# A change to a kernel

A Trainium2 kernel in Tile. Each change is traced through the code before it is run; then its result is given, and at the end why.

## The inputs

From the reference program:

~~~python
D_MODEL = 1024
BATCH = 1
SEQ = 4096
DEPTH = 1
MIX_WIDTH = D_MODEL
CONV_WIDTH = MIX_WIDTH // 2
ATTN_HEADS = 8
HEAD_DIM = (MIX_WIDTH - CONV_WIDTH) // ATTN_HEADS
ATTN_WIDTH = ATTN_HEADS * HEAD_DIM
CONV_K = 3
DILATED_CONFIGS = ((128, 1), (512, 4), (2048, 16))
Q_BLOCK = 128
NUM_BUCKETS = 32
MAX_DISTANCE = 1024
EPS = 1e-6
NEG = -1e30
kernel_name = "hybrid_shortconv_dilated_attn_block"
_drawn_inputs = setup_inputs
def setup_inputs(seed: int = 0) -> dict:
    key = jax.random.key(seed)
    ks = jax.random.split(key, 9)
    proj_cols = 4 * CONV_WIDTH + 4 * ATTN_WIDTH
    x = jax.random.normal(ks[0], (BATCH, SEQ, D_MODEL), jnp.float32)
    norm_w = 1.0 + 0.05 * jax.random.normal(ks[1], (D_MODEL,), jnp.float32)
    w_in = jax.random.normal(ks[2], (D_MODEL, proj_cols), jnp.float32) * D_MODEL ** -0.5
    conv_w = jax.random.normal(ks[3], (CONV_K, CONV_WIDTH), jnp.float32) * CONV_K ** -0.5
    conv_b = 0.01 * jax.random.normal(ks[4], (CONV_WIDTH,), jnp.float32)
    q_norm_w = 1.0 + 0.05 * jax.random.normal(ks[5], (HEAD_DIM,), jnp.float32)
    k_norm_w = 1.0 + 0.05 * jax.random.normal(ks[6], (HEAD_DIM,), jnp.float32)
    rel_bias = 0.5 * jax.random.normal(ks[7], (NUM_BUCKETS, ATTN_HEADS), jnp.float32)
    w_out = jax.random.normal(ks[8], (MIX_WIDTH, D_MODEL), jnp.float32) * MIX_WIDTH ** -0.5
    return {"x": x, "norm_w": norm_w, "w_in": w_in, "conv_w": conv_w, "conv_b": conv_b,
            "q_norm_w": q_norm_w, "k_norm_w": k_norm_w, "rel_bias": rel_bias, "w_out": w_out}
def setup_inputs(seed=0):
    import zlib
    import numpy as np
    out = dict(_drawn_inputs(seed))
    spreads = {}
    factors = {'conv_b': 8.0, 'q_norm_w': 8.0, 'k_norm_w': 8.0, 'rel_bias': 3.227}
    for name, (base, spread) in spreads.items():
        noise = np.random.default_rng([zlib.crc32(name.encode()), seed]).standard_normal(out[name].shape)
        drawn = base * np.exp(spread * noise) if base else spread * noise
        out[name] = __import__('jax').numpy.asarray(drawn.astype(out[name].dtype))
    for name, factor in factors.items():
        out[name] = (out[name] * factor).astype(out[name].dtype)
    return out
~~~

## The kernel

This version passes the check below.

~~~python
import math
from contextlib import ExitStack
import concourse.bass as bass
import concourse.tile as tile
from concourse import mybir
from concourse._compat import with_exitstack
import concourse._compat as _compat
def _warn_once_fixed(msg, *args, **kwargs):
    kwargs.pop("level", None)
_compat.warn_once_per_call_stack = _warn_once_fixed
_compat.log.warn_once_per_call_stack = _warn_once_fixed
F32 = mybir.dt.float32
F32R = mybir.dt.float32r
F16 = mybir.dt.float16
I32 = mybir.dt.int32
AF = mybir.ActivationFunctionType
OP = mybir.AluOpType
AX = mybir.AxisListType
PSUM = bass.MemoryType.PSUM
DRAM = bass.MemoryType.DRAM
S = 4096
D = 1024
WC = 4 * D
H = 8
DH = 64
KT = D // 128
NT = S // 128
DILS = (1, 4, 16)
HALF = 64
NBK = 32
EPS = 1e-6
RW = 2 * (DH + 2)
P_SCALE = 16384.0
V_SCALE = 1024.0
QK_SCALE = 1024.0
BIG = 3.0e38
VEC = 383
AHEAD = 8
F1 = 17
JOIN0 = (2, 3)
WO = (10, 1)
def dap(t, off, dims):
    return bass.AP(tensor=t.tensor, offset=t.offset + off, ap=[list(d) for d in dims])
@with_exitstack
def tile_hybrid_block(
    ctx: ExitStack,
    tc: tile.TileContext,
    x: bass.AP,
    norm_w: bass.AP,
    w_in: bass.AP,
    conv_w: bass.AP,
    conv_b: bass.AP,
    q_norm_w: bass.AP,
    k_norm_w: bass.AP,
    rel_bias: bass.AP,
    w_out: bass.AP,
    onehot: bass.AP,
    out: bass.AP,
):
    nc = tc.nc
    ctx.enter_context(tc.manual_schedule())
    xf = x.rearrange("b s d -> (b s) d")
    of = out.rearrange("b s d -> (b s) d")
    dram = ctx.enter_context(tc.tile_pool(name="dram", bufs=1, space=DRAM))
    hT_d = [dram.tile([128, KT, 256], F32, name=f"hT{c}") for c in range(16)]
    q_d = dram.tile([S, H, 128], F16, name="q_d")
    k_d = dram.tile([S, H, 192], F16, name="k_d")
    v_d = dram.tile([S, H, 128], F16, name="v_d")
    sz_d = dram.tile([S, 512], F32, name="sz_d")
    y_d = dram.tile([4, 128, S], F32, name="y_d")
    o_d0 = [dram.tile([S // 4, 4, RW], F32, name=f"o_d0_{i}") for i in range(4)]
    o_d = [None] + [dram.tile([S, 4, RW], F32, name=f"o_d{g}") for g in (1, 2)]
    def o_rows(g, t):
        rows = o_d[g][t * 128:(t + 1) * 128] if g else o_d0[t // 8][t % 8 * 128:(t % 8 + 1) * 128]
        return rows.rearrange("p a e -> p (a e)")
    vec_d = dram.tile([H, 3, VEC], F32, name="vec_d")
    bv_d = dram.tile([H, 3, 128, VEC], F32, name="bv_d")
    consts = ctx.enter_context(tc.tile_pool(name="consts", bufs=1))
    wpool = ctx.enter_context(tc.tile_pool(name="wpool", bufs=1))
    stage = [None]
    def bank(n, shape, dt=F32):
        return ps.tile(shape, dt, name=f"bank{n % 8}")
    identf = consts.tile([128, 128], F32, name="identf")
    ident16 = consts.tile([128, 128], F16, name="ident16")
    alpha = consts.tile([128, 1], F32, name="alpha")
    cvec = consts.tile([128, DH], F32, name="cvec")
    cw = consts.tile([128, 4, 4], F32, name="cw")
    wh = [wpool.tile([128, 512], F32R, name=f"wh{i}") for i in range(16)]
    wl = [wpool.tile([128, 512], F32R, name=f"wl{i}") for i in range(16)]
    hbh, hbl = [None, None], [None, None]
    def h_tiles(i):
        hbh[i] = wpool.tile([128, KT, 256], F32R, name=f"hbh{i}")
        hbl[i] = wpool.tile([128, KT, 256], F32R, name=f"hbl{i}")
    h_tiles(0)
    def split(hi, lo, src, hi_eng, lo_eng):
        if len(hi.shape) == 3 and len(src.shape) == 2:
            src = src.rearrange("p (a b) -> p a b", a=hi.shape[1])
        if hi_eng is nc.scalar:
            nc.scalar.activation(hi, src, AF.Copy)
        else:
            hi_eng.tensor_copy(hi, src)
        lo_eng.tensor_tensor(lo, src, hi.bitcast(F32), op=OP.subtract)
    def stage_in(src):
        st = stage[0].tile([128, 512], F32, name="wst")
        nc.sync.dma_start(st if len(src.ap) == 2 else st.rearrange("p (a b) -> p a b", a=src.ap[1][1]), src)
        return st
    def w_tasks(pieces, ahead=3):
        got = {}
        def dma(n):
            got[n] = stage_in(pieces[n][2])
        def spl(n):
            hi, lo, _, he, le = pieces[n]
            split(hi, lo, got.pop(n), he, le)
        tasks = [lambda n=n: dma(n) for n in range(ahead)]
        for n in range(len(pieces)):
            tasks.append(lambda n=n: spl(n))
            if n + ahead < len(pieces):
                tasks.append(lambda n=n: dma(n + ahead))
        return tasks
    def spaced(tasks, first, gap):
        out = tasks[:4] + [lambda: None] * first
        for n, task in enumerate(tasks[4:]):
            out.append(task)
            if n % 2 or n > 7:
                out += [lambda: None] * gap
        return out
    def run_tasks(tasks, n=None):
        for _ in range(len(tasks) if n is None else min(n, len(tasks))):
            tasks.pop(0)()
    def conv_w_pieces(sweep, g):
        pieces = []
        for kt in range(KT):
            src = dap(w_in, kt * 128 * WC + (2 * sweep + g) * 128, [[WC, 128], [512, 4], [1, 128]])
            pieces.append((wh[g * 8 + kt], wl[g * 8 + kt], src,
                           *((nc.scalar, nc.gpsimd if kt % 2 else nc.vector) if sweep == 0 else (nc.scalar if kt % 2 else nc.vector, nc.gpsimd))))
        return pieces
    def w_out_pieces(g):
        pieces = []
        for i in range(8 * g, 8 * g + 8):
            kt, j = i // 2, i % 2
            src = w_out[kt * 128:(kt + 1) * 128, j * 512:(j + 1) * 512]
            pieces.append((wh[i], wl[i], src, nc.scalar, nc.gpsimd if i % 2 else nc.vector))
        return pieces
    phA = ExitStack()
    stage[0] = phA.enter_context(tc.tile_pool(name="stageA", bufs=4))
    pa = phA.enter_context(tc.tile_pool(name="pa", bufs=1))
    ps = ctx.enter_context(tc.tile_pool(name="ps", bufs=1, space=PSUM))
    wh2 = [pa.tile([128, 512], F32R, name=f"wh2_{i}") for i in range(16)]
    wl2 = [pa.tile([128, 512], F32R, name=f"wl2_{i}") for i in range(16)]
    vinv = pa.tile([128, 512], F32, name="vinv")
    mhalf = pa.tile([128, H], F32, name="mhalf")
    nc.vector.memset(mhalf, -0.5)
    XT = {}
    def load_x(t):
        XT[t] = pa.tile([128, D], F32, name="xt", bufs=2)
        nc.sync.dma_start(XT[t], xf[t * 128:(t + 1) * 128, :])
    load_x(0)
    nwc = pa.tile([128, KT], F32, name="nwc")
    nc.sync.dma_start(nwc, dap(norm_w, 0, [[1, 128], [128, KT]]))
    load_x(1)
    jp = pa.tile([128, 128], I32, name="wk", bufs=3)
    nc.gpsimd.iota(jp, pattern=[[1, 128]], base=0, channel_multiplier=-1)
    nc.vector.tensor_scalar(identf, jp, 0.0, None, op0=OP.is_equal)
    nc.vector.tensor_copy(ident16, identf)
    ones = pa.tile([128, 128], F32R, name="ones")
    nc.vector.tensor_scalar(ones, jp, 0.0, 1.0, op0=OP.mult, op1=OP.add)
    def w_in_piece(cg, kt):
        return w_in[kt * 128:(kt + 1) * 128, cg * 512:(cg + 1) * 512]
    def rsqrt1(ss, n, scale, tag):
        ms = pa.tile([128, n], F32, name="rs_m" + tag, bufs=4)
        r0 = pa.tile([128, n], F32, name="rs_r" + tag, bufs=4)
        nc.vector.tensor_scalar(ms, ss, scale, EPS, op0=OP.mult, op1=OP.add)
        nc.gpsimd.tensor_tensor(r0, ms, mhalf[:, :n], op=OP.pow)
        return ms, r0
    def rsqrt2(rs, mul):
        ms, r0 = rs
        tt = pa.tile(ms.shape, F32, name=f"rs_t{ms.shape[1]}", bufs=2)
        nc.vector.tensor_tensor(tt, r0, r0, op=OP.mult)
        nc.vector.tensor_tensor(tt, tt, ms, op=OP.mult)
        nc.vector.tensor_scalar(tt, tt, -0.5 * mul, 1.5 * mul, op0=OP.mult, op1=OP.add)
        nc.vector.tensor_tensor(r0, r0, tt, op=OP.mult)
        return r0
    HT = {}
    RX = {}
    def stats1(t):
        sq = pa.tile([128, D], F16, name="xsq")
        ss = pa.tile([128, 1], F32, name="ssx", bufs=2)
        nc.scalar.activation(sq, XT[t], AF.Square, accum_out=ss)
        RX[t] = rsqrt1(ss, 1, 1.0 / D, "x")
    def stats2(t):
        nc.vector.tensor_scalar(XT[t], XT[t], rsqrt2(RX.pop(t), 1.0), None, op0=OP.mult)
    def x_transpose(t, b0=4, eng=nc.gpsimd):
        half = slice((t % 2) * 128, (t % 2) * 128 + 128)
        hi, lo = hbh[(t // 2) % 2][:, :, half], hbl[(t // 2) % 2][:, :, half]
        hs = []
        for g in range(2):
            p = bank(b0 + g, [128, 4, 128])
            h32 = pa.tile([128, 4, 128], F32, name="h32", bufs=3)
            for k in range(4):
                kt = 4 * g + k
                nc.tensor.transpose(p[:, k, :], XT[t][:, kt * 128:(kt + 1) * 128], identf)
            s = slice(4 * g, 4 * g + 4)
            nc.vector.tensor_tensor(h32, p, nwc[:, s, None].to_broadcast([128, 4, 128]), op=OP.mult)
            hs.append((h32, s))
        for h32, s in hs:
            nc.scalar.activation(hi[:, s], h32, AF.Copy)
            eng.tensor_tensor(lo[:, s], h32, hi[:, s].bitcast(F32), op=OP.subtract)
            nc.sync.dma_start(hT_d[t // 2][:, s, half], h32)
        HT[t] = (hi, lo)
    def mm(ts, j, hi_w, lo_w, between=None, run=1):
        out = [bank(j + n, [128, 512]) for n in range(len(ts))]
        for k0 in range(0, KT, run):
            for n, (p, t) in enumerate(zip(out, ts)):
                hi, lo = HT[t]
                for kt in range(k0, k0 + run):
                    nc.tensor.matmul(p, hi[:, kt, :], hi_w[kt], start=kt == 0, stop=False)
                    nc.tensor.matmul(p, hi[:, kt, :], lo_w[kt], start=False, stop=False)
                    nc.tensor.matmul(p, lo[:, kt, :], hi_w[kt], start=False, stop=kt == KT - 1)
                    if n == len(ts) - 1:
                        for task in (between or {}).get(kt, ()):
                            task()
        return out
    Q16 = {}
    PQ = {}
    def post_qk1(t, which, p):
        sq = pa.tile([128, 512], F32, name="wk", bufs=3)
        nc.scalar.activation(sq, p, AF.Square)
        ss = pa.tile([128, H], F32, name="ssq", bufs=2)
        nc.vector.tensor_reduce(ss, sq.rearrange("p (h d) -> p h d", h=H), axis=AX.X, op=OP.add)
        PQ[t, which] = (p, rsqrt1(ss, H, 1.0 / DH, "q"))
    def post_qk2(t, which, buf=None):
        p, rs = PQ.pop((t, which))
        r = rsqrt2(rs, 1.0 if which == "q" else QK_SCALE)
        qn = pa.tile([128, H, DH], F32, name="wk", bufs=3)
        nc.vector.tensor_tensor(qn, p.rearrange("p (h d) -> p h d", h=H),
                                r[:, :, None].to_broadcast([128, H, DH]), op=OP.mult)
        if which == "q":
            nc.vector.tensor_tensor(qn, qn, cvec[:, None, :].to_broadcast([128, H, DH]), op=OP.mult)
        w = 128 if which == "q" else 192
        q16 = pa.tile([128, H, w], F16, name="h16" + (buf or which), bufs=1 if which == "q" else 2)
        nc.scalar.activation(q16[:, :, 0:DH], qn, AF.Copy)
        nc.vector.tensor_tensor(q16[:, :, DH:128], qn, q16[:, :, 0:DH], op=OP.subtract)
        if which == "k":
            nc.gpsimd.tensor_copy(q16[:, :, 128:192], q16[:, :, 0:DH])
        Q16[t, which] = q16
    def qk_store(t, which):
        nc.sync.dma_start((q_d if which == "q" else k_d)[t * 128:(t + 1) * 128], Q16.pop((t, which)))
    def post_v(t, p):
        v16 = pa.tile([128, H, 128], F16, name="h16v")
        v32 = pa.tile([128, 512], F32, name="wk", bufs=3)
        nc.vector.tensor_tensor(v32, p, vs, op=OP.mult)
        pv = v32.rearrange("p (h d) -> p h d", h=H)
        nc.scalar.activation(v16[:, :, 0:DH], pv, AF.Copy)
        nc.vector.tensor_tensor(v16[:, :, DH:128], pv, v16[:, :, 0:DH], op=OP.subtract)
        nc.sync.dma_start(v_d[t * 128:(t + 1) * 128], v16)
    def post_z(t, p):
        sz = pa.tile([128, 512], F32, name="wk", bufs=3)
        nc.scalar.activation(sz, p, AF.Tanh, scale=0.5)
        nc.vector.scalar_tensor_tensor(sz, sz, 1.0, p, op0=OP.add, op1=OP.mult)
        nc.gpsimd.tensor_tensor(sz, sz, vinv, op=OP.mult)
        nc.sync.dma_start(sz_d[t * 128:(t + 1) * 128], sz)
    vs = pa.tile([128, 512], F32, name="vs")
    def w_steps():
        W = ((4, wh[0:8], wl[0:8]), (5, wh[8:16], wl[8:16]), (6, wh2[0:8], wl2[0:8]), (7, wh2[8:16], wl2[8:16]))
        pieces = [(cg, kt, hi[kt], lo[kt]) for cg, hi, lo in W for kt in range(KT)]
        got = {}
        spare = [wpool.tile([128, 2048], F32, name=n) for n in ("hbh1", "hbl1")]
        def dma(n):
            if n >= len(pieces):
                return
            i = n % 12
            if i < 4:
                got[n] = stage_in(w_in_piece(*pieces[n][:2]))
            else:
                got[n] = spare[i // 4 - 1][:, (i % 4) * 512:(i % 4 + 1) * 512]
                nc.sync.dma_start(got[n], w_in_piece(*pieces[n][:2]))
        for n in range(AHEAD):
            dma(n)
        def step(n):
            cg, kt, hi, lo = pieces[n]
            raw = got.pop(n)
            if cg == 6:
                nc.scalar.activation(wh2[8 + kt], raw, AF.Abs, scale=nwc[:, kt:kt + 1])
            split(hi, lo, raw, nc.scalar, LO[n])
            dma(n + AHEAD)
        LO = [nc.gpsimd if n in (0, 1) or n > 8 and n % 3 == 2 else nc.vector for n in range(len(pieces))]
        return [lambda n=n: step(n) for n in range(len(pieces))]
    def v_sums():
        pcs = bank(7, [128, 512])
        for n in range(KT):
            nc.tensor.matmul(pcs, ones, wh2[8 + n], start=n == 0, stop=n == KT - 1)
        nc.vector.tensor_scalar(vinv, pcs, 1e-30, None, op0=OP.max)
    def v_scales():
        nc.vector.reciprocal(vs, vinv)
        nc.vector.tensor_scalar(vs, vs, V_SCALE, None, op0=OP.mult)
        nc.vector.tensor_scalar(vinv, vinv, 0.5 / (V_SCALE * P_SCALE), None, op0=OP.mult)
    rb = pa.tile([NBK + 1, H], F32, name="rb")
    ria = pa.tile([128, 1], F32, name="ria")
    OH = {}
    def bias_load(g):
        if g == 0:
            nc.vector.memset(rb, 1.0)
            nc.sync.dma_start(rb[0:NBK, :], rel_bias)
        OH[g] = pa.tile([128, 512], F32, name="wk", bufs=3)
        nc.sync.dma_start(OH[g][0:NBK + 1, 0:VEC], onehot[:, g, :])
    def bias_rows(g):
        if g == 0:
            nc.vector.reciprocal(ria, alpha)
        oh = OH.pop(g)
        bv = pa.tile([128, 512], F32, name="wk", bufs=3)
        p = bank(4, [128, 512])
        nc.tensor.matmul(p[0:H, 0:VEC], rb, oh[0:NBK + 1, 0:VEC], start=True, stop=True)
        nc.vector.tensor_scalar(bv[0:H, 0:VEC], p[0:H, 0:VEC], ria[0:H, :], BIG, op0=OP.mult, op1=OP.min)
        nc.sync.dma_start(vec_d[:, g, :], bv[0:H, 0:VEC])
    def bias_copies(g):
        nc.sync.dma_start(dap(bv_d, g * 128 * VEC, [[3 * 128 * VEC, H], [VEC, 128], [1, VEC]]),
                          dap(vec_d, g * VEC, [[3 * VEC, H], [0, 128], [1, VEC]]))
    def first_chunk_pieces():
        pieces = []
        for g in range(4):
            s = slice(2 * g, 2 * g + 2)
            pieces.append((hbh[0][:, s], hbl[0][:, s], hT_d[0][:, s], nc.scalar, nc.vector))
        return pieces
    def taps():
        for j in range(3):
            nc.sync.dma_start(cw[:, :, j], dap(conv_w, j * 512, [[1, 128], [128, 4]]))
        nc.sync.dma_start(cw[:, :, 3], dap(conv_b, 0, [[1, 128], [128, 4]]))
    def gains():
        nc.vector.scalar_tensor_tensor(cq[:, 2, :], cq[:, 0, :], -0.125, cq[:, 1, :], op0=OP.mult, op1=OP.mult)
        cab = pa.tile([128, DH], F32, name="cab")
        nc.vector.scalar_tensor_tensor(cab, cq[:, 2, :], -1.0, cq[:, 2, :], op0=OP.mult, op1=OP.max)
        cm = pa.tile([128, 2], F32, name="cm")
        nc.vector.tensor_reduce(cm[:, 0:1], cab, axis=AX.X, op=OP.max)
        nc.vector.tensor_scalar(cm[:, 0:1], cm[:, 0:1], 1e-30, None, op0=OP.max)
        nc.vector.tensor_scalar(alpha, cm[:, 0:1], 1.0 / (QK_SCALE * QK_SCALE), None, op0=OP.mult)
        nc.vector.reciprocal(cm[:, 1:2], cm[:, 0:1])
        nc.vector.tensor_scalar(cvec, cq[:, 2, :], cm[:, 1:2], QK_SCALE, op0=OP.mult, op1=OP.mult)
    WQ, WK, WV, WZ = (wh[0:8], wl[0:8]), (wh[8:16], wl[8:16]), (wh2[0:8], wl2[0:8]), (wh2[8:16], wl2[8:16])
    tw = w_steps()
    cq = pa.tile([128, 3, DH], F32, name="cq")
    nc.sync.dma_start(cq[:, 0, :], dap(q_norm_w, 0, [[0, 128], [1, DH]]))
    nc.sync.dma_start(cq[:, 1, :], dap(k_norm_w, 0, [[0, 128], [1, DH]]))
    step = lambda: run_tasks(tw, 1)
    stats1(0)
    stats1(1)
    stats2(0)
    stats2(1)
    run_tasks(tw, 2)
    x_transpose(0, 4, nc.vector)
    run_tasks(tw, 2)
    x_transpose(1, 6)
    run_tasks(tw, 4)
    pq = mm((0, 1), 0, *WQ, {kt: [step] for kt in range(KT)}, 4)
    between = {kt: [step] for kt in range(KT)}
    between[0].append(lambda: post_qk1(0, "q", pq[0]))
    between[1].append(lambda: post_qk1(1, "q", pq[1]))
    between[2].append(gains)
    between[3].append(lambda: post_qk2(0, "q"))
    between[5].append(lambda: post_qk2(1, "q", "v"))
    pk = mm((0, 1), 2, *WK, between)
    load_x(2)
    load_x(3)
    between = {kt: [step] for kt in range(KT)}
    between[0] += [lambda: post_qk1(0, "k", pk[0]), lambda: qk_store(0, "q")]
    between[1].append(lambda: post_qk1(1, "k", pk[1]))
    between[2].append(lambda: qk_store(1, "q"))
    between[3].append(lambda: post_qk2(0, "k"))
    between[5].append(lambda: post_qk2(1, "k"))
    between[0].remove(step)
    between[1].remove(step)
    between[2][0] = v_sums
    for kt in (4, 5, 6):
        between[kt].append(step)
    pv = mm((0, 1), 0, *WV, between)
    between = {kt: [] for kt in range(KT)}
    between[0].append(lambda: qk_store(0, "k"))
    between[1].append(lambda: stats1(2))
    between[2].append(lambda: stats2(2))
    between[3] += [lambda: h_tiles(1), lambda: x_transpose(2), v_scales]
    between[4] += [lambda: qk_store(1, "k"), lambda: stats1(3)]
    between[5].append(lambda: post_v(0, pv[0]))
    between[6].append(lambda: stats2(3))
    between[7].append(lambda: post_v(1, pv[1]))
    pz = mm((0, 1), 2, *WZ, between)
    pq = mm((2,), 0, *WQ)[0]
    post_z(0, pz[0])
    post_z(1, pz[1])
    for t in range(2, NT - 2):
        post_qk1(t, "q", pq)
        x_transpose(t + 1)
        load_x(t + 2)
        post_qk2(t, "q")
        pk = mm((t,), 1, *WK)[0]
        if 6 <= t < 9:
            bias_load(t - 6)
        post_qk1(t, "k", pk)
        stats1(t + 2)
        pv = mm((t,), 2, *WV)[0]
        qk_store(t, "q")
        post_qk2(t, "k")
        stats2(t + 2)
        post_v(t, pv)
        pz = mm((t,), 3, *WZ)[0]
        post_z(t, pz)
        if t + 1 < NT - 2:
            pq = mm((t + 1,), 0, *WQ)[0]
        else:
            break
        qk_store(t, "k")
        if 6 <= t < 9:
            bias_rows(t - 6)
        if 9 <= t < 12:
            bias_copies(t - 9)
        if t == 12:
            taps()
        if t == 13:
            nc.vector.tensor_scalar(cw, cw, 0.5, None, op0=OP.mult)
    a, b = NT - 2, NT - 1
    tw = w_tasks(first_chunk_pieces() + conv_w_pieces(0, 0) + conv_w_pieces(0, 1), 4)
    run_tasks(tw, 4)
    x_transpose(b)
    nxt = lambda: run_tasks(tw, 2)
    between = {n: [nxt] for n in range(8)}
    between[0] = [lambda: qk_store(a - 1, "k")]
    pq = mm((a, b), 0, *WQ, between)
    between = {n: [nxt] for n in range(8)}
    between[0] = [lambda: post_qk1(a, "q", pq[0]), lambda: post_qk1(b, "q", pq[1])]
    between[2].append(lambda: post_qk2(a, "q"))
    between[4].append(lambda: post_qk2(b, "q", "v"))
    pk = mm((a, b), 2, *WK, between)
    between = {n: [nxt] for n in range(8)}
    between[0] = [lambda: post_qk1(a, "k", pk[0]), lambda: post_qk1(b, "k", pk[1]), lambda: qk_store(a, "q")]
    between[2].append(lambda: qk_store(b, "q"))
    between[2].append(lambda: post_qk2(a, "k"))
    between[4].append(lambda: post_qk2(b, "k"))
    pv = mm((a, b), 4, *WV, between)
    run_tasks(tw)
    between = {0: [lambda: post_v(a, pv[0])], 2: [lambda: qk_store(a, "k")], 3: [lambda: post_v(b, pv[1])],
               4: [lambda: qk_store(b, "k")]}
    pz = mm((a, b), 0, *WZ, between)
    post_z(a, pz[0])
    post_z(b, pz[1])
    phA.close()
    phB = ExitStack()
    stage[0] = phB.enter_context(tc.tile_pool(name="stageB", bufs=4))
    pb = phB.enter_context(tc.tile_pool(name="pb", bufs=1))
    YC, YA, PR = {}, {}, {}
    def y_src(t):
        return dap(y_d, t * 128, [[S, 128], [128 * S, 4], [1, 128]])
    def y_piece(t):
        a, b = divmod(t % 4, 2)
        at = (slice(None), slice(4 * a, 4 * a + 4), slice(128 * b, 128 * b + 128))
        YC[t] = (hbh[0][at], hbl[0][at])
        return (*YC[t], y_src(t), nc.scalar, nc.gpsimd)
    def conv_half(t, j):
        hi, lo = YC[t]
        PR[t, j] = p = bank((2 * t + j) % 6, [128, 512])
        for kt in range(4):
            w_h, w_l = wh[2 * kt + j], wl[2 * kt + j]
            nc.tensor.matmul(p, hi[:, kt, :], w_h, start=kt == 0, stop=False)
            nc.tensor.matmul(p, hi[:, kt, :], w_l, start=False, stop=False)
            yield
            nc.tensor.matmul(p, lo[:, kt, :], w_h, start=False, stop=False)
            yield
    M = {}
    def c_room1():
        m = wpool.tile([128, 2048], F32, name="hbh1")
        M["co", 0] = m[:, 0:1584]
        M["jn"] = [m[:, 1584 + 64 * i:1648 + 64 * i] for i in range(2)]
        M["sz", 0] = pb.tile([128, 512], F32, name="hb32", bufs=2)
        M["ja0", 0] = pb.tile([128, 512], F32, name="hb32", bufs=2)
    def c_room2():
        m = [pb.tile([128, 2048], F32, name=n) for n in ("qs0", "qs1", "ks0", "ks1", "kx0", "kx1")]
        M["co", 1], M["co", 2] = m[0][:, 0:1584], m[1][:, 0:1584]
        M["sz", 1], M["sz", 2], M["ja2"], M["ja0", 1] = (m[2][:, 512 * i:512 * i + 512] for i in range(4))
        M["xr", 0], M["xr", 1], M["xr", 2] = m[3][:, 0:1024], m[3][:, 1024:2048], m[4][:, 0:1024]
        M["res", 0], M["res", 1], M["ja1"] = m[4][:, 1024:2048], m[5][:, 0:1024], m[5][:, 1024:1536]
    def c_room3():
        y = wpool.tile([128, 4, 4, 128], F32R, name="hbl1")
        M["ya"] = [(y[:, 2 * i], y[:, 2 * i + 1]) for i in range(2)]
    def c_load(t):
        co, sz = M["co", t % 3], M["sz", t % 3]
        for g in range(3):
            nc.sync.dma_start(co[:, g * 528:(g + 1) * 528], o_rows(g, t))
        nc.sync.dma_start(sz, sz_d[t * 128:(t + 1) * 128])
    def xr_load(t):
        nc.sync.dma_start(M["xr", t % 3], xf[t * 128:(t + 1) * 128])
    def join(t):
        ot = M["co", t % 3].rearrange("p (g h e) -> p g h e", g=3, h=H)
        nm, dn = ot[:, :, :, DH], ot[:, :, :, DH + 1]
        jn = M["jn"][t % 2]
        mn, den = jn[:, 0:H], jn[:, H:2 * H]
        w, dd = (jn[:, (2 + 3 * i) * H:(5 + 3 * i) * H].rearrange("p (g h) -> p g h", g=3) for i in range(2))
        a = [m.rearrange("p (h e) -> p h e", h=H) for m in (M["ja0", t % 2], M["ja1"], M["ja2"])]
        nc.vector.tensor_tensor(mn, nm[:, 0], nm[:, 1], op=OP.min)
        nc.vector.tensor_tensor(mn, mn, nm[:, 2], op=OP.min)
        nc.vector.tensor_tensor(w, mn[:, None, :].to_broadcast([128, 3, H]), nm, op=OP.subtract)
        nc.scalar.activation(w, w, AF.Exp)
        yield
        nc.vector.tensor_tensor(dd, w, dn, op=OP.mult)
        nc.vector.tensor_tensor(den, dd[:, 0], dd[:, 1], op=OP.add)
        nc.vector.tensor_tensor(den, den, dd[:, 2], op=OP.add)
        nc.vector.reciprocal(mn, den)
        nc.vector.tensor_tensor(w, w, mn[:, None, :].to_broadcast([128, 3, H]), op=OP.mult)
        yield
        for g in (2, 0, 1):
            eng = nc.gpsimd if g == 2 else nc.vector
            eng.tensor_tensor(a[g], ot[:, g, :, 0:DH], w[:, g, :, None].to_broadcast([128, H, DH]), op=OP.mult)
        yield
        nc.vector.tensor_tensor(a[0], a[0], a[1], op=OP.add)
        nc.vector.tensor_tensor(a[0], a[0], a[2], op=OP.add)
        (nc.gpsimd if t > 1 else nc.vector).tensor_tensor(a[0], a[0], M["sz", t % 3].rearrange("p (h e) -> p h e", h=H), op=OP.mult)
    def y_transpose(t):
        ya = M["ja0", t % 2]
        YA[t] = p = bank(6 + t % 2, [128, 4, 128])
        for j in range(4):
            nc.tensor.transpose(p[:, j, :], ya[:, j * 128:(j + 1) * 128], identf)
    def y_split(t):
        split(*M["ya"][t % 2], YA.pop(t), nc.scalar, nc.vector)
    def attn_half(t, between=None):
        res, xr = M["res", t % 2], M["xr", t % 3]
        hi, lo = M["ya"][t % 2]
        for j in range(2):
            p = PR.pop((t, j))
            for kt in range(4):
                w_h, w_l = wh[2 * (kt + 4) + j], wl[2 * (kt + 4) + j]
                nc.tensor.matmul(p, hi[:, kt, :], w_h, start=False, stop=False)
                nc.tensor.matmul(p, hi[:, kt, :], w_l, start=False, stop=False)
                nc.tensor.matmul(p, lo[:, kt, :], w_h, start=False, stop=kt == 3)
            c = slice(j * 512, (j + 1) * 512)
            nc.vector.tensor_tensor(res[:, c], p, xr[:, c], op=OP.add)
            if between:
                next(between, None)
            if t == NT - 1:
                nc.sync.dma_start(of[t * 128:(t + 1) * 128, c], res[:, c])
        if t < NT - 1:
            nc.sync.dma_start(of[t * 128:(t + 1) * 128, :], res)
    HP = {}
    def load_h(n, g):
        if n < 32:
            h32 = pb.tile([128, 2, 256], F32, name="hb32", bufs=2)
            nc.sync.dma_start(h32, hT_d[n % 16][:, 2 * g:2 * g + 2])
            HP[n, g] = h32
    def split_h(n, g):
        if n < 32:
            s = slice(2 * g, 2 * g + 2)
            split(hbh[n % 2][:, s], hbl[n % 2][:, s], HP.pop((n, g)), nc.vector, nc.gpsimd)
    MB, GB = {}, {}
    bg = []
    todo = []
    def conv_tail(c, cg, m, gt):
        w = 257 if c == 15 else 256
        cc = ctile("cc", 257, 2)
        k = cw[:, cg, :]
        a = 1 if c == 0 else 0
        t0 = c * 256 - 1
        def f0():
            nc.vector.tensor_scalar(cc[:, :w], m[:, 0:w], k[:, 0:1], k[:, 3:4], op0=OP.mult, op1=OP.add)
        def f1():
            nc.vector.scalar_tensor_tensor(cc[:, :w], m[:, 1:1 + w], k[:, 1:2], cc[:, :w], op0=OP.mult, op1=OP.add)
        def f2():
            nc.vector.scalar_tensor_tensor(cc[:, :w], m[:, 2:2 + w], k[:, 2:3], cc[:, :w], op0=OP.mult, op1=OP.add)
            nc.gpsimd.tensor_tensor(cc[:, :w], cc[:, :w], gt[:, :w], op=OP.mult)
        def f3():
            nc.sync.dma_start(y_d[cg, :, t0 + a:t0 + w], cc[:, a:w])
        return [f0, f1, f2] + [lambda: None] * 10 + [f3]
    load_h(1, 0)
    load_h(1, 1)
    early = {}
    for name, w, bufs in (("mb0", 259, 2), ("gb0", 257, 2), ("cu", 256, 1), ("ct", 256, 1), ("cc", 257, 2)):
        early[name] = pb.tile([128, w], F32, name=name, bufs=bufs)
    def ctile(name, w, bufs=1):
        return early.pop(name) if name in early else pb.tile([128, w], F32, name=name, bufs=bufs)
    def conv_gen():
        ne = 0
        for n in range(32):
            sweep, c = divmod(n, 16)
            hi, lo = hbh[n % 2], hbl[n % 2]
            for g in range(2):
                cg = 2 * sweep + g
                m = ctile(f"mb{g}", 259, 2)
                gt = ctile(f"gb{g}", 257, 2)
                if c == 0:
                    if g == 1:
                        run_tasks(bg)
                    nc.vector.memset(m[:, 0:2], 0.0)
                    nc.vector.memset(gt[:, 0:1], 0.0)
                else:
                    nc.vector.tensor_copy(m[:, 0:2], MB[g][:, 256:258])
                    nc.vector.tensor_copy(gt[:, 0:1], GB[g][:, 256:257])
                if c == 15:
                    nc.vector.memset(m[:, 258:259], 0.0)
                MB[g], GB[g] = m, gt
                cu = ct = None
                for e, j in enumerate((0, 2, 3, 1)):
                    p = bank((2, 0, 1)[ne % 3], [128, 256])
                    ne += 1
                    for kt in range(KT):
                        wj = slice(j * 128, j * 128 + 128)
                        w_h, w_l = wh[g * 8 + kt][:, wj], wl[g * 8 + kt][:, wj]
                        nc.tensor.matmul(p, w_h, hi[:, kt, :], start=kt == 0, stop=False)
                        nc.tensor.matmul(p, w_h, lo[:, kt, :], start=False, stop=False)
                        nc.tensor.matmul(p, w_l, hi[:, kt, :], start=False, stop=kt == KT - 1)
                        if kt < KT - 1:
                            yield
                    if j == 0:
                        cu = ctile("cu", 256)
                        nc.scalar.activation(cu, p, AF.Copy)
                    elif j == 2:
                        nc.vector.tensor_tensor(m[:, 2:258], p, cu, op=OP.mult)
                    elif j == 3:
                        ct = ctile("ct", 256)
                        nc.scalar.activation(ct, p, AF.Tanh, scale=0.5)
                        nc.vector.scalar_tensor_tensor(ct, ct, 1.0, p, op0=OP.add, op1=OP.mult)
                    else:
                        nc.vector.tensor_tensor(gt[:, 1:257], p, ct, op=OP.mult)
                        todo.extend(conv_tail(c, cg, m, gt))
                    if g == 0:
                        split_h(n + 1, e)
                        load_h(n + 1 + (e + 2) // 4, (e + 2) % 4)
                    yield
                if c == 15:
                    run_tasks(bg)
                    if n < 31 or g == 0:
                        pieces = conv_w_pieces(1, g) if sweep == 0 else w_out_pieces(g)
                        bg.extend(spaced(w_tasks(pieces, 4), 6, 1))
                if n == 30 and g == 1:
                    bg.extend(spaced(w_tasks([y_piece(t) for t in range(4)], 4), 6, 1))
        c_room1()
        c_load(0)
        m = wpool.tile([128, 2048], F32, name="hbl1")
        pieces = w_out_pieces(1)
        raw = [m[:, i * 512:(i + 1) * 512] for i in range(4)]
        for n, piece in enumerate(pieces):
            if n < 4:
                nc.sync.dma_start(raw[n], piece[2])
            else:
                raw.append(stage_in(piece[2]))
        bg.extend([lambda: None] * WO[0])
        for st, (hi, lo, _, he, le) in zip(raw, pieces):
            bg.append(lambda hi=hi, lo=lo, st=st, he=he, le=le: split(hi, lo, st, he, le))
            bg.extend([lambda: None] * WO[1])
        for t, j in ((0, 0), (0, 1), (1, 0)):
            yield from conv_half(t, j)
    dense = conv_gen()
    state = dict(done=False, owed=0.0)
    def fill(n):
        state["owed"] += n
        while state["owed"] >= 1.0 and not state["done"]:
            state["owed"] -= 1.0
            if bg:
                bg.pop(0)()
            if todo:
                todo.pop(0)()
            try:
                next(dense)
            except StopIteration:
                state["done"] = True
    qs = [pb.tile([128, S], F16, name=f"qs{i}") for i in range(2)]
    ks = [pb.tile([128, S], F16, name=f"ks{i}") for i in range(2)]
    kx = [pb.tile([128, S], F16, name=f"kx{i}") for i in range(2)]
    bt = pb.tile([128, 4, 2, 256], F32, name="bt")
    def b_slot(pr, g):
        return 3 if pr == 3 and g == 1 else g
    def load_bias(pr, g):
        for i in range(2):
            nc.sync.dma_start(bt[:, b_slot(pr, g), i, :], dap(bv_d, ((2 * pr + i) * 3 + g) * 128 * VEC + 127, [[VEC - 1, 128], [1, 256]]))
    def load_stacks(pr, a, b):
        for i in range(2):
            h = 2 * pr + i
            for dst, src in ((qs, q_d[a:b, h, :]), (ks, k_d[a:b, h, 0:128]), (kx, k_d[a:b, h, 64:192])):
                nc.sync.dma_start(dst[i][:, a:b], src, transpose=True)
    VR = H * 128
    def v_rows(pr, tok, dims):
        return dap(v_d, tok * VR + pr * 256, dims)
    def load_v(pr, g, grp):
        d = DILS[g]
        vt = pb.tile([128, 12, 256], F16, name="vt", bufs=2)
        if d == 16:
            r = grp * 4
            nc.sync.dma_start(vt[0:64, 0:4, :], v_rows(pr, r, [[16 * VR, 64], [VR, 4], [1, 256]]))
            nc.sync.dma_start(vt[:, 4:8, :], v_rows(pr, 16 * 64 + r, [[16 * VR, 128], [VR, 4], [1, 256]]))
            nc.sync.dma_start(vt[64:128, 8:12, :], v_rows(pr, 16 * 192 + r, [[16 * VR, 64], [VR, 4], [1, 256]]))
        elif d == 4:
            r = grp
            nc.sync.dma_start(vt[0:64, 0, :], v_rows(pr, r, [[4 * VR, 64], [1, 256]]))
            nc.sync.dma_start(vt[:, 1:8, :], v_rows(pr, 4 * 64 + r, [[4 * VR, 128], [512 * VR, 7], [1, 256]]))
            nc.sync.dma_start(vt[64:128, 8, :], v_rows(pr, 4 * 960 + r, [[4 * VR, 64], [1, 256]]))
        else:
            lo = 1 if grp == 0 else 0
            hi = 8 if grp == 3 else 9
            nc.sync.dma_start(vt[:, lo:hi, :], v_rows(pr, 128 * (8 * grp + lo) - 64, [[VR, 128], [128 * VR, hi - lo], [1, 256]]))
            if grp == 0:
                nc.sync.dma_start(vt[0:64, 0, :], v_rows(pr, 0, [[VR, 64], [1, 256]]))
            if grp == 3:
                nc.sync.dma_start(vt[64:128, 8, :], v_rows(pr, S - 64, [[VR, 64], [1, 256]]))
        return vt
    groups = [(pr, g, grp) for pr in range(4) for g in ((0, 2, 1) if pr < 3 else (1, 2, 0))
              for grp in range(4)]
    units = []
    for gi, (pr, g, grp) in enumerate(groups):
        d = DILS[g]
        for b in range(8):
            if d == 16:
                r, n, nb = grp * 4 + b // 2, b % 2, 2
                vidx = (b // 2 + 4 * n, b // 2 + 4 * n + 4)
            elif d == 4:
                r, n, nb, vidx = grp, b, 8, (b, b + 1)
            else:
                r, n, nb, vidx = 0, 8 * grp + b, 32, (b, b + 1)
            lead, last = n == 0, n == nb - 1
            units.append(dict(pr=pr, g=g, d=d, grp=grp, gi=gi, b=b, r=r, q0=128 * n,
                              k0=128 * n - (0 if lead else 64), kn=256 - 64 * lead - 64 * last,
                              b0=64 if lead else 0, vidx=vidx,
                              cut=(0, 64 if lead or last else 128),
                              rows=[(0, 64 if lead else 128), (64, 64) if last else (0, 128)]))
    VT, OT, ST = {}, {}, {}
    def cols(d, r, a, n):
        return slice(r + d * a, r + d * (a + n - 1) + 1, d)
    def qk(u):
        U = units[u]
        if U["b"] == 0:
            OT[U["gi"]] = pb.tile([128, 8, 2, DH + 2], F32, name="ot", bufs=2)
        p = bank(3 if u % 2 else 6, [128, 2, 256])
        qc, kc = cols(U["d"], U["r"], U["q0"], 128), cols(U["d"], U["r"], U["k0"], U["kn"])
        for i in range(2):
            nc.tensor.matmul(p[:, i, 0:U["kn"]], qs[i][:, qc], ks[i][:, kc], start=True, stop=False)
            nc.tensor.matmul(p[:, i, 0:U["kn"]], qs[i][:, qc], kx[i][:, kc], start=False, stop=True)
        ST[u] = p
    def logits(u):
        U = units[u]
        ot, kn, p = OT[U["gi"]], U["kn"], ST[u]
        L = pb.tile([128, 2, 256], F32, name="L", bufs=3)
        for i in range(2):
            nc.vector.tensor_tensor_reduce(
                out=L[:, i, 0:kn], in0=p[:, i, 0:kn], in1=bt[:, b_slot(U["pr"], U["g"]), i, U["b0"]:U["b0"] + kn],
                scale=alpha, scalar=BIG, op0=OP.add, op1=OP.min, accum_out=ot[:, U["b"], i, DH:DH + 1])
        ST[u] = L
    def exps(u):
        U = units[u]
        ot, kn, b, L = OT[U["gi"]], U["kn"], U["b"], ST[u]
        for i in range(2):
            nc.scalar.activation(L[:, i, 0:kn], L[:, i, 0:kn], AF.Exp, scale=-1.0,
                                 bias=ot[:, b, i, DH:DH + 1], accum_out=ot[:, b, i, DH + 1:DH + 2])
    def tr(u):
        L = ST[u]
        p = bank(4 if u % 2 else 7, [128, 2, 2, 128])
        for j, c0 in enumerate(units[u]["cut"]):
            for i in range(2):
                nc.tensor.transpose(p[:, j, i, :], L[:, i, c0:c0 + 128], identf)
        ST[u] = p
    def p_hi(u):
        hi = pb.tile([128, 2, 2, 128], F16, name="ph", bufs=2)
        nc.scalar.activation(hi, ST[u], AF.Copy, scale=P_SCALE)
        ST[u] = (ST[u], hi)
    def p_lo(u):
        p, hi = ST[u]
        lo = pb.tile([128, 2, 2, 128], F16, name="pl", bufs=2)
        nc.vector.scalar_tensor_tensor(lo, p, P_SCALE, hi, op0=OP.mult, op1=OP.subtract)
        ST[u] = (hi, lo)
    def av(u):
        U = units[u]
        hi, lo = ST.pop(u)
        vt = VT[U["gi"]]
        p = bank(5, [128, 2, 2 * DH])
        for i in range(2):
            seq = []
            for j, (r0, rows) in enumerate(U["rows"]):
                v = vt[r0:r0 + rows, U["vidx"][j], i * 128:i * 128 + 128]
                seq.append((lo[r0:r0 + rows, j, i, :], v[:, 0:DH], p[:, i, 0:DH]))
                seq.append((hi[r0:r0 + rows, j, i, :], v, p[:, i, :]))
            seq = [seq[1], seq[0], seq[2], seq[3]]
            for n, (a, v, o) in enumerate(seq):
                nc.tensor.matmul(o, a, v, start=n == 0, stop=n == len(seq) - 1)
        nc.scalar.activation(OT[U["gi"]][:, U["b"], :, 0:DH], p[:, :, DH:2 * DH], AF.Copy)
        ST[u] = p
    def o_sum(u):
        U = units[u]
        ot = OT[U["gi"]]
        o = ot[:, U["b"], :, 0:DH]
        nc.vector.tensor_tensor(o, o, ST.pop(u)[:, :, 0:DH], op=OP.add)
    def o_store(gi):
        U = units[8 * gi]
        ot = OT.pop(gi)
        g, grp, d = U["g"], U["grp"], U["d"]
        base, R = U["pr"] * RW, 4 * RW
        src = ot.rearrange("p b i e -> p b (i e)")
        if d == 16:
            for n in range(2):
                dst = dap(o_d[g], (2048 * n + 4 * grp) * R + base, [[16 * R, 128], [R, 4], [1, RW]])
                nc.sync.dma_start(dst, src[:, n:8:2, :])
        elif d == 4:
            nc.sync.dma_start(dap(o_d[g], grp * R + base, [[4 * R, 128], [512 * R, 8], [1, RW]]), src)
        else:
            nc.sync.dma_start(dap(o_d0[grp], base, [[R, 128], [128 * R, 8], [1, RW]]), src)
    NU = len(units)
    start, tail = 48, 0
    per = (2048 + 24 - start) / (NU - tail)
    fill(F1)
    load_stacks(0, 0, 512)
    load_bias(0, 0)
    VT[0] = load_v(*groups[0])
    fill(start - F1)
    for u in range(2):
        qk(u)
        logits(u)
    exps(0)
    first = None
    for u in range(NU):
        U = units[u]
        if U["b"] == 0 and U["gi"] + 1 < len(groups):
            VT[U["gi"] + 1] = load_v(*groups[U["gi"] + 1])
        tr(u)
        p_hi(u)
        if u + 1 < NU:
            exps(u + 1)
        fill(per / 2)
        p_lo(u)
        if u > 0:
            av(u - 1)
        if u + 2 < NU:
            qk(u + 2)
        if u + 3 == NU:
            c_room2()
            c_load(1)
            xr_load(0)
        if u > 0:
            o_sum(u - 1)
        if u + 2 < NU:
            logits(u + 2)
        if u > 8 and U["b"] == 1:
            o_store(U["gi"] - 1)
        fill(per / 2)
        if state["done"]:
            for _ in range(4):
                if bg:
                    bg.pop(0)()
        if u >= NU - JOIN0[0]:
            first = first or join(0)
            for _ in range(JOIN0[1]):
                next(first, None)
        pr = U["pr"]
        if pr == 0 and U["g"] == 0 and U["grp"] == 0:
            if U["b"] < 4:
                load_stacks(0, max(512, 1024 * U["b"]), 1024 * U["b"] + 1024)
            if U["b"] == 4:
                load_bias(0, 2)
                load_bias(0, 1)
                load_bias(3, 1)
        if pr < 3 and U["g"] == 1:
            if U["grp"] == 3 and U["b"] in (1, 3, 5):
                a = {1: 0, 3: 1024, 5: 2048}[U["b"]]
                load_stacks(pr + 1, a, a + 1024)
                if U["b"] == 5:
                    load_stacks(pr + 1, 3072, S)
                    if pr < 2:
                        load_bias(pr + 1, 1)
            if U["grp"] == 0 and U["b"] == 0:
                load_bias(pr + 1, 0)
                load_bias(pr + 1, 2)
    while not state["done"]:
        fill(1)
    list(conv_half(1, 1))
    av(NU - 1)
    list(first)
    o_sum(NU - 1)
    o_store(U["gi"])
    run_tasks(todo)
    run_tasks(bg)
    list(conv_half(2, 0))
    y_transpose(0)
    c_room3()
    y_split(0)
    list(conv_half(2, 1))
    c_load(2)
    xr_load(1)
    second = join(1)
    next(second)
    next(second)
    for t in range(NT):
        piece = None
        if t + 3 < NT:
            c_load(t + 3)
        if t + 2 < NT:
            xr_load(t + 2)
        if t + 4 < NT:
            piece = y_piece(t + 4)
            raw = stage_in(piece[2])
        attn_half(t, second if t == 0 else None)
        if t + 3 < NT:
            list(conv_half(t + 3, 0))
        if t + 1 < NT:
            y_transpose(t + 1)
            y_split(t + 1)
        if t + 3 < NT:
            list(conv_half(t + 3, 1))
        if piece:
            split(piece[0], piece[1], raw, piece[3], piece[4])
        if t + 2 < NT:
            list(join(t + 2))
    phB.close()
def _onehot():
    import numpy as np
    a = np.zeros((NBK + 1, 3, VEC), np.float32)
    hb, me = NBK // 2, NBK // 4
    for g, d in enumerate(DILS):
        for u in range(VEC):
            j = u - 191
            if abs(j) > HALF:
                a[NBK, g, u] = 1e30
                continue
            n = abs(j * d)
            big = me + int(math.log(max(n, 1) / me) / math.log(1024 / me) * (hb - me)) if n >= me else n
            a[(hb if j > 0 else 0) + min(big, hb - 1), g, u] = -1.0
    return a
_INS = ['x', 'norm_w', 'w_in', 'conv_w', 'conv_b', 'q_norm_w', 'k_norm_w', 'rel_bias', 'w_out']
_OUTS = [((1, 4096, 1024), 'float32')]
def kernel(**inputs):
    import numpy as _np
    import concourse.bacc as _bacc
    import concourse.tile as _tile
    from concourse import mybir as _mybir
    from concourse.bass_utils import run_bass_kernel_spmd as _run
    nc = _bacc.Bacc("TRN2", target_bir_lowering=False, num_devices=1)
    arrays, args = {}, []
    named = [(n, _np.ascontiguousarray(inputs[n])) for n in _INS] + [("onehot", _onehot())]
    for name, a in named:
        arrays[f"in_{name}_dram"] = a
        args.append(nc.dram_tensor(f"in_{name}_dram", a.shape, _mybir.dt.from_np(a.dtype), kind="ExternalInput").ap())
    for i, (shape, dtype) in enumerate(_OUTS):
        dt = _mybir.dt.from_np(_np.dtype(dtype))
        args.append(nc.dram_tensor(f"out_{i}_dram", shape, dt, kind="ExternalOutput").ap())
    with _tile.TileContext(nc) as tc:
        tile_hybrid_block(tc, *args)
    r = _run(nc, [arrays], core_ids=[0])
    got = tuple(r.results[0][f"out_{i}_dram"] for i in range(len(_OUTS)))
    return got[0]
~~~

## The check

Each version is built for the chip and then run in the instruction-level simulator with its race detector on. The run must end, and the outputs must be finite and agree with the reference within bounds. A version can fail by a data race, a semaphore race, a deadlock, NaN or inf, wrong values, a read of memory that it has not written, or a refusal by the build. The simulator fills memory that was never written with NaN and refuses most reads of bytes that still belong to an earlier tile. Tile gives a tile its slot at its first write; tiles of one tag take their slots in the order in which the code first writes them, while other ready work may be reordered; a deadlock over slots is found when the kernel is built.

## Change 1, to the kernel above

~~~diff
--- before.py
+++ after.py
@@ -665,11 +665,10 @@
     def load_bias(pr, g):
         for i in range(2):
             nc.sync.dma_start(bt[:, b_slot(pr, g), i, :], dap(bv_d, ((2 * pr + i) * 3 + g) * 128 * VEC + 127, [[VEC - 1, 128], [1, 256]]))
-    def load_stacks(pr, a, b):
-        for i in range(2):
-            h = 2 * pr + i
-            for dst, src in ((qs, q_d[a:b, h, :]), (ks, k_d[a:b, h, 0:128]), (kx, k_d[a:b, h, 64:192])):
-                nc.sync.dma_start(dst[i][:, a:b], src, transpose=True)
+    def load_stacks(pr, i, a, b):
+        h = 2 * pr + i
+        for dst, src in ((qs, q_d[a:b, h, :]), (ks, k_d[a:b, h, 0:128]), (kx, k_d[a:b, h, 64:192])):
+            nc.sync.dma_start(dst[i][:, a:b], src, transpose=True)
     VR = H * 128
     def v_rows(pr, tok, dims):
         return dap(v_d, tok * VR + pr * 256, dims)
@@ -797,7 +796,8 @@
     start, tail = 48, 0
     per = (2048 + 24 - start) / (NU - tail)
     fill(F1)
-    load_stacks(0, 0, 512)
+    for i in range(2):
+        load_stacks(0, i, 0, 512)
     load_bias(0, 0)
     VT[0] = load_v(*groups[0])
     fill(start - F1)
@@ -841,20 +841,22 @@
                 next(first, None)
         pr = U["pr"]
         if pr == 0 and U["g"] == 0 and U["grp"] == 0:
-            if U["b"] < 4:
-                load_stacks(0, max(512, 1024 * U["b"]), 1024 * U["b"] + 1024)
-            if U["b"] == 4:
+            if U["b"] < 2:
+                load_stacks(0, U["b"], 512, 1024)
+            elif U["b"] < 4:
+                load_stacks(0, U["b"] - 2, 1024, 2048)
+            elif U["b"] == 4:
                 load_bias(0, 2)
                 load_bias(0, 1)
                 load_bias(3, 1)
+        if pr == 0 and U["g"] == 0 and U["grp"] == 1 and U["b"] < 4:
+            load_stacks(0, U["b"] % 2, 2048 + 1024 * (U["b"] // 2), 3072 + 1024 * (U["b"] // 2))
         if pr < 3 and U["g"] == 1:
-            if U["grp"] == 3 and U["b"] in (1, 3, 5):
-                a = {1: 0, 3: 1024, 5: 2048}[U["b"]]
-                load_stacks(pr + 1, a, a + 1024)
-                if U["b"] == 5:
-                    load_stacks(pr + 1, 3072, S)
-                    if pr < 2:
-                        load_bias(pr + 1, 1)
+            if U["grp"] == 3:
+                c = 1024 * (U["b"] // 2)
+                load_stacks(pr + 1, U["b"] % 2, c, c + 1024)
+                if U["b"] == 5 and pr < 2:
+                    load_bias(pr + 1, 1)
             if U["grp"] == 0 and U["b"] == 0:
                 load_bias(pr + 1, 0)
                 load_bias(pr + 1, 2)
~~~

### Trace

1. The hunks in the diff's order.
 - Hunk 1: `load_stacks(pr, a, b)` becomes `load_stacks(pr, i, a, b)`. It now issues three transposing DMAs for one head, into `qs[i]`, `ks[i]`, `kx[i]` (tags `qs0/1`, `ks0/1`, `kx0/1` in `pb`, each `[128, 4096]` F16).
 - Hunk 2: the opening load becomes a loop over `i`, columns 0..512.
 - Hunk 3a: for pair 0, group 0, grp 0, trips b=0,1 load 512..1024 for heads 0,1, and b=2,3 load 1024..2048 for heads 0,1. The bias loads stay at b=4.
 - Hunk 3b: in grp 1, b=0..3 load 2048..3072 (heads 0,1), then 3072..4096 (heads 0,1).
 - Hunk 3c: for pairs 1 to 3, the loads go out one head per trip over all eight trips of the last group, with `c = 1024 * (b // 2)`. `load_bias(pr + 1, 1)` stays at b=5.
 No PSUM bank, pool tag or shape changes, and every semaphore is generated.

2. Operand legality of the narrower call. The body is the old inner statement: `nc.sync.dma_start(dst[i][:, a:b], src, transpose=True)`, 2-byte data, SBUF destination, SP queue. The row counts are 512 or 1024, all multiples of 16, and column starts are multiples of 1024 bytes. The Trainium skill's page on DMA asks for HWDGE, an SBUF destination, a 2-byte dtype, a partition dim that is a multiple of 16 and 32-byte alignment. All are met. All transposes stay on one issuing engine, so the two-stream corruption described there has no second stream. Closed.

3. Coverage of pair 0. Head 0 gets 0..512, 512..1024 (b=0), 1024..2048 (b=2), 2048..3072 (grp 1, b=0), 3072..4096 (grp 1, b=2). Head 1 gets the same ranges at b=0 of the opening loop, then b=1, b=3, and grp 1 b=1 and b=3. Every column is eventually written. What remains is when, against the reads.

4. Reads in code order for pair 0, d=1. `n = 8 * grp + b`, `k0=128 * n - (0 if lead else 64)`, `kn=256 - 64 * lead - 64 * last`, and `cols` steps by 1.
 - unit 0: queries 0..128, keys 0..192
 - unit 1: queries 128..256, keys 64..320
 - unit 2: queries 256..384, keys 192..448
 - unit 3: queries 384..512, keys 320..576
 - unit 4: queries 512..640, keys 448..704
 Units 0 and 1 are issued before the loop. Within trip u, `qk(u + 2)` stands before the load block at the end of the body.

5. First trips by hand. Trip u=0: `qk(2)` reads keys to 448, covered by the opening 512. Then `load_stacks(0, 0, 512, 1024)` runs for head 0 only. Trip u=1: `qk(3)` comes first and loops `for i in range(2)`. For i=0, `ks[0][:, 320:576]` is covered. For i=1, `ks[1][:, 320:576]` and `kx[1][:, 320:576]` are read, while head 1 has only columns 0..512. The load `load_stacks(0, 1, 512, 1024)` sits at the bottom of trip u=1.

6. Does anything else write `ks[1][:, 512:576]` before that read? Tile `ks1` is created after `phB` opens. Its only writers are `load_stacks`, and the only earlier call for head 1 is the opening one with b=512. `c_room2` creates a different tile of that tag at `u + 3 == NU`, far later. So 64 columns of `ks[1]` and of `kx[1]` have no writer in code order before unit 3's matmuls.

7. Can the scheduler move the later DMA ahead of the read? Dependencies come from code order: the matmul reads, then the DMA writes the same bytes, so the tracked edge is write-after-read and holds the DMA behind the matmul. The order is therefore fixed the wrong way round, which also means this is not an unordered pair. Before the change, trip u=0 loaded both heads to 1024, one trip ahead of unit 3.

8. What do the unread bytes hold? `pb` is opened after `phA.close()`, so its slots can lie over `pa` tiles such as `wh2` or `xt`, or over bytes not yet used. In the first case the bytes still belong to an earlier tile; in the second they are unwritten. Either way the first fault is at the matmul's read of the moving operand, before any NaN could travel through `logits` to an output.

9. The rest of pair 0. Trip u=2: `qk(4)` needs head 1 to 704, loaded at u=1; fine. Trip u=5: `qk(7)` needs keys 832..1088, and 1024..2048 was loaded at u=2 and u=3. Trip u=13: `qk(15)` needs 1856..2112, loaded at u=8 and u=9. Trip u=21: `qk(23)` needs up to 3136, loaded at u=10 and u=11. The d=16 units start at unit 32, after everything. Only unit 3, head 1, is early.

10. Pair changes: does a reload overwrite columns a later unit of the old pair reads? In group 1, grp 3, d=4, r=3, unit n reads keys from column 3 + 4·(128n − 64).
 - b=0 writes 0..1024; units through 2 are issued, and unit 3 starts at 4·320 + 3 = 1283.
 - b=2 writes 1024..2048; the next unit, 5, starts at 2307.
 - b=4 writes 2048..3072; the next unit, 7, starts at 3331.
 - b=6 writes 3072..4096; unit 7 was issued at b=5.
 Odd trips are looser still. No old data is lost.

11. New data at the change of pair. `qk` of the new pair's unit 0 is issued at b=6 and needs keys to 192 (d=1), or columns to 764 inclusive (pair 3, d=4). Both heads have 0..1024 from b=0 and b=1. Unit 1 at b=7 needs columns up to 1276 for pair 3; 1024..2048 arrived at b=2 and b=3. Closed.

12. Bias. `load_bias(pr + 1, 1)` at b=5 follows `logits(u + 2)`, which is unit 7 of the last group, so the old slot has been read. Closed.

13. Weighing. One fault stands: unit 3's head-1 matmuls read key columns 512..576 of `ks[1]` and `kx[1]` before their load is issued. It is met on every schedule, in the second trip of the loop. The alternatives rank below it: NaN on the way would be a later symptom, and a race is excluded because the write-after-read edge orders the pair. The forecast is a refused read of unwritten or foreign bytes.

Verdict before the run: it reads memory that it has not written, or goes out of bounds (chance of passing: 3 in 100).

### Result

The version read memory that it had not written, or went out of bounds.

~~~text
RuntimeError: Attempt to read data for sbuf tensor ks1_6417 (id: 940) accessed memory that's potentially conflicting with
  - wl2_2_160 (line 149, id: 63)
~~~

## Trying a fix

Step 5 found this: `qk(3)` reads 64 columns of `ks[1]` before trip u=1 loads them. The message's ks1_6417 (id: 940) is that tile; wl2_2_160 (line 149, id: 63) is the earlier `wl2` tile still owning bytes there, the first case of step 8.

~~~diff
--- before.py
+++ after.py
@@ -842,7 +842,8 @@
         pr = U["pr"]
         if pr == 0 and U["g"] == 0 and U["grp"] == 0:
-            if U["b"] < 2:
-                load_stacks(0, U["b"], 512, 1024)
-            elif U["b"] < 4:
+            if U["b"] == 0:
+                load_stacks(0, 0, 512, 1024)
+                load_stacks(0, 1, 512, 1024)
+            elif U["b"] in (2, 3):
                 load_stacks(0, U["b"] - 2, 1024, 2048)
             elif U["b"] == 4:
~~~

Both heads now reach column 1024 at the end of trip u=0, before `qk(3)` reads keys 320..576. Trip u=1 issues no stack load, and the test `in (2, 3)` keeps head index -1 out. Later loads stay one head per trip: `qk(7)` needs 1088 with 2048 present, `qk(15)` 2112 with 4096, `qk(23)` 3136 with 4096. No tile or byte count changes. The remaining risk is a fault at a pair change that the first one hid; the recount shows none. Chance of passing: 92 in 100.

The patched version passed the check.

The pass confirms that head 1's late 512..1024 load was the only fault the check met. It shows nothing of a chip. The patch cures the fault, since the load now precedes the read in code order. It gives up part of the split: trip u=0 issues six transposes and trip u=1 none. The numbers in the try hold. "Later loads stay one head per trip" is true from u=2 on.

## Why change 1 failed

The deciding rule, from the stated check and the message, is that most reads of bytes still belonging to an earlier tile are refused, this matmul's read of its moving operand included; a load later in code order cannot supply the read. Before the change, trip u=0 loaded both heads to 1024, ahead of `qk(3)`. A chip would be harmed too, by the code order: head 1's logits for unit 3 would use leftover bytes as keys (not run).

The trace in hindsight. Steps 5 and 7 decided it, and both hold. Step 3 misplaces head 1's opening load: that loop runs over `i`, not `b`, and head 1 is its pass i=1; the ranges stand.

The result settles the doubt in step 8: the bytes belonged to an earlier tile, `wl2_2`, where the step offered `wh2` or `xt` as examples and unused bytes as an alternative. Apart from head 1's 512..1024 load, which step 9 has at u=1 and the patch moves to u=0, the patched version leaves the loads of steps 9 to 12 in place, and its pass bears out that nothing there hid a second fault for the check.

To carry over. When a prefetch is split by head across loop trips, recompute for each head the last column read by the compute issued ahead (here `qk(u + 2)`), and check that head's load stands earlier in code order.
